# A change to a kernel

A Trainium2 kernel in Tile. Each change is traced through the code before it is run; then its result is given, and at the end why.

## The inputs

From the reference program:

~~~python
D_MODEL = 1024
BATCH = 1
SEQ = 1024
DEPTH = 1
DEC_BATCH = 8
DEC_SEQ = 4
PAST_LEN = 1024
PAGE_SIZE = 128
CHUNK = 128
A_GROUPS = 4
A_GROUP_DIM = 128
A_WIDTH = A_GROUPS * A_GROUP_DIM
HEAD_DIM = 64
KV_HEADS = 4
DIL_PAIRS = ((128, 1), (512, 4), (2048, 16))
N_DIL = len(DIL_PAIRS)
Q_HEADS = N_DIL * KV_HEADS
Q_W = Q_HEADS * HEAD_DIM
KV_W = KV_HEADS * HEAD_DIM
BAND = 128
MAX_WINDOW = 2048
C_WIDTH = 512
CONV_W = 3
D_FF = -(-(8 * D_MODEL) // (3 * 256)) * 256
EPS = 1e-6
SPLIT_SIZES = (A_WIDTH, A_WIDTH, Q_W, KV_W, KV_W, C_WIDTH, C_WIDTH, C_WIDTH, D_MODEL, D_MODEL, D_MODEL)
SPLIT_IDX = tuple(sum(SPLIT_SIZES[:i + 1]) for i in range(len(SPLIT_SIZES) - 1))
IN_W = sum(SPLIT_SIZES)
kernel_name = 'hybrid_gated_gmlp_dilated_conv_decoder_step'
_drawn_inputs = setup_inputs
def setup_inputs(seed: int = 0) -> dict:
    key = jax.random.key(seed)
    ks = jax.random.split(key, 24)
    f32 = jnp.float32
    def nrm(i, shape, scale):
        return jax.random.normal(ks[i], shape, f32) * scale
    win = min(MAX_WINDOW, PAST_LEN)
    return {
        'x_prompt': nrm(0, (BATCH, SEQ, D_MODEL), 1.0),
        'x_sample': nrm(1, (DEC_BATCH, DEC_SEQ, D_MODEL), 1.0),
        'cache_k_win': nrm(2, (DEPTH, DEC_BATCH, win, KV_HEADS, HEAD_DIM), 1.0),
        'cache_v_win': nrm(3, (DEPTH, DEC_BATCH, win, KV_HEADS, HEAD_DIM), 1.0),
        'state_conv': nrm(4, (DEPTH, DEC_BATCH, CONV_W - 1, C_WIDTH), 1.0),
        'g_pre_mix': 1.0 + nrm(5, (DEPTH, D_MODEL), 0.02),
        'g_post_mix': 1.0 + nrm(6, (DEPTH, D_MODEL), 0.02),
        'g_pre_ffn': 1.0 + nrm(7, (DEPTH, D_MODEL), 0.02),
        'g_post_ffn': 1.0 + nrm(8, (DEPTH, D_MODEL), 0.02),
        'w_in': nrm(9, (DEPTH, D_MODEL, IN_W), D_MODEL ** -0.5),
        'a_ln_g': 1.0 + nrm(10, (DEPTH, A_WIDTH), 0.02),
        'a_ln_b': nrm(11, (DEPTH, A_WIDTH), 0.02),
        'a_ws': nrm(12, (DEPTH, A_GROUPS, CHUNK, CHUNK), CHUNK ** -0.5),
        'a_bs': 1.0 + nrm(13, (DEPTH, A_GROUPS, CHUNK), 0.02),
        'c_conv_w': nrm(14, (DEPTH, CONV_W, C_WIDTH), CONV_W ** -0.5),
        'c_conv_b': nrm(15, (DEPTH, C_WIDTH), 0.02),
        'w_br_a': nrm(16, (DEPTH, A_WIDTH, D_MODEL), A_WIDTH ** -0.5),
        'w_br_b': nrm(17, (DEPTH, KV_W, D_MODEL), KV_W ** -0.5),
        'w_br_c': nrm(18, (DEPTH, C_WIDTH, D_MODEL), C_WIDTH ** -0.5),
        'b_gate': nrm(19, (DEPTH, 3 * D_MODEL), 0.02),
        'w_o': nrm(20, (DEPTH, D_MODEL, D_MODEL), D_MODEL ** -0.5),
        'w_ff_gate': nrm(21, (DEPTH, D_MODEL, D_FF), D_MODEL ** -0.5),
        'w_ff_up': nrm(22, (DEPTH, D_MODEL, D_FF), D_MODEL ** -0.5),
        'w_ff_down': nrm(23, (DEPTH, D_FF, D_MODEL), D_FF ** -0.5),
    }
def setup_inputs(seed=0):
    import zlib
    import numpy as np
    out = dict(_drawn_inputs(seed))
    spreads = {}
    factors = {'g_post_mix': 3.324,
     'g_pre_ffn': 3.443,
     'g_post_ffn': 56.138,
     'a_ln_g': 19.941,
     'a_ln_b': 20.26,
     'a_bs': 6.192,
     'c_conv_b': 4.378,
     'b_gate': 8.0}
    for name, (base, spread) in spreads.items():
        noise = np.random.default_rng([zlib.crc32(name.encode()), seed]).standard_normal(out[name].shape)
        drawn = base * np.exp(spread * noise) if base else spread * noise
        out[name] = jnp.asarray(drawn.astype(out[name].dtype))
    for name, factor in factors.items():
        out[name] = (out[name] * factor).astype(out[name].dtype)
    return out
~~~

## The kernel

This version passes the check below. Parts that the changes do not touch are left out, as marked.

~~~python
from contextlib import ExitStack, nullcontext
from itertools import chain
import concourse.bass as bass
import concourse.tile as tile
from concourse import mybir
from concourse._compat import with_exitstack
F32 = mybir.dt.float32
F32R = mybir.dt.float32r
AF = mybir.ActivationFunctionType
ALU = mybir.AluOpType
AX = mybir.AxisListType
P = 128
D = 1024
KD = D // P
TP = 1024
TS = 32
T = TP + TS
NB = 3
BW = T // NB
PB = (BW, BW, TP - 2 * BW)
LB = (slice(0, 384), slice(384, 768), slice(768, T))
LW = 384
QW = T // 4
QP = 288
H = 64
NKV = 4
AW = 512
# ... lines 28 to 31 left out
NEG = -1.0e30
REFETCH = 4
NKS = 672
SLOPES = [[2.0 ** (-8.0 * (g * NKV + h + 1) / 12.0) * DIL[g] for h in range(NKV)] for g in range(3)]
U_K, U_UA, U_Q, U_C, U_G = 0, 2, 6, 12, 24
U_BA, U_BC, U_BB = 48, 52, 56
U_O, U_FF = 58, 66
N_UNITS = U_FF + 3 * NF
# ... lines 40 to 51 stand in the diff
@with_exitstack
def tile_decoder_step(ctx: ExitStack, tc: tile.TileContext, i, o):
    nc = tc.nc
    SB, PS = bass.MemoryType.SB, bass.MemoryType.PSUM
    cp = ctx.enter_context(tc.tile_pool(name="cp", bufs=1))
    up = ctx.enter_context(tc.tile_pool(name="up", bufs=32))
    wp = ctx.enter_context(tc.tile_pool(name="wp", bufs=3))
# ... lines 59 to 65 stand in the diff
        serial[0] += 1
        return f"{s}_{serial[0]}"
    def U(dt=F32, w=T):
        return up.tile([P, w], dt, tag="U", name=nm("U"))
    def V(dt=F32):
        return vp.tile([P, T], dt, tag="V", name=nm("V"))
    banks = {"mm": 2, "s": 4, "t": 1, "o": 1}
    turn = [0]
    def psum(tag=None):
        if tag is None:
            turn[0] += 1
            tag = ("mm", "s", "s")[turn[0] % 3]
        return pp.tile([P, 512], F32, tag=tag, name=nm(tag), bufs=banks[tag])
    def norm_bank():
        return psum("t")
    def const(name, shape, src=None, dt=F32):
        t = cp.tile(shape, dt, tag=name, name=name)
        if src is not None:
            fill(t, src)
        return t
    def small(shape, tag, bufs=2, dt=F32):
        return sp.tile(shape, dt, tag=tag, name=nm(tag), bufs=bufs)
    def tmp(tag="ta"):
        return small([P, 2 * QW], tag, 3)
# ... lines 90 to 92 left out
    def split(x, hi, lo, eng=None):
        nc.scalar.copy(hi, x)
        (eng or nc.vector).tensor_tensor(out=lo, in0=x, in1=hi.bitcast(F32), op=ALU.subtract)
    as_written = [False]
# ... lines 97 to 99 left out
    def mm3(out, w, x, start, stop, onto=False):
        matmul(out, w[0], x[0], start=start, stop=False, skip_group_check=onto)
        matmul(out, w[0], x[1], start=False, stop=False, skip_group_check=onto)
        matmul(out, w[1], x[0], start=False, stop=stop, skip_group_check=onto)
    order = _unit_order()
    ready, fetched, pace = [], [0], [None]
    def load(n):
        raw = wp.tile([P, 1024], F32, tag="wr", name=nm("wr"), bufs=3)
        pace[0] = nc.sync.dma_start(out=raw, in_=i["w"][n])
        return raw
    def fill(out, in_):
        with tc.issue_after(pace[0].ins):
            nc.sync.dma_start(out=out, in_=in_)
    def fetch(n, spare=False, raw=None):
        raw = raw or load(n)
        if spare:
            kept = U_O <= n < U_O + REFETCH + 2
            hi, lo = (V(F32R) if kept else U(F32R))[:, :1024], (V(F32R) if n == U_O + REFETCH else U(F32R))[:, :1024]
        else:
            hi = wp.tile([P, 1024], F32R, tag="wh", name=nm("wh"), bufs=3)
            lo = wp.tile([P, 1024], F32R, tag="wl", name=nm("wl"), bufs=3)
        split(raw, hi, lo, nc.gpsimd if U_O <= n < U_O + KD and not spare else None)
        return hi, lo
    def ahead(n):
        while len(ready) < n and fetched[0] < len(order):
            m, spare = order[fetched[0]]
            ready.append((m, fetch(m, spare)))
            fetched[0] += 1
    def unit(n, more=1):
        ahead(1 + more)
        m, halves = ready.pop(0)
        assert m == n, (m, n)
        return halves
    def bs(b):
        return slice(b * BW, (b + 1) * BW)
# ... lines 135 to 142 left out
        ps = norm_bank()
# ... lines 144 to 159 left out
    G_PM, G_QM, G_PF, G_QF, V_BG, V_CW, V_CB = 0, 8, 16, 24, 32, 56, 68
    def vec(off):
        return vecs[:, off : off + 1]
    h_hi = [U(F32R) for _ in range(KD)]
    h_lo = [U(F32R) for _ in range(KD)]
    def load_blk(src, parts=1, ts=None):
        ts = ts or [U() for _ in range(3)]
# ... lines 167 to 174 left out
    def blk(ts, k):
        return ts[k // 3][:, (k % 3) * BW : (k % 3 + 1) * BW]
    def first_sums(xt):
        sums = []
        for q in range(2):
            ssum = small([P, LW], "ssum", 3)[:, :BW]
            for k in range(4 * q, 4 * q + 4):
                sq = ssum if k % 4 == 0 else tmp()[:, :BW]
                nc.scalar.activation(sq, blk(xt, k), AF.Square)
                if k % 4:
                    nc.vector.tensor_add(ssum, ssum, sq)
            sums.append(ssum)
        return sums
    def proj(w, b, ps):
        for k in range(KD):
            c = slice(k * P, (k + 1) * P)
            mm3(
                ps[:, :BW],
                (w[0][:, c], w[1][:, c]),
                (h_hi[k][:, bs(b)], h_lo[k][:, bs(b)]),
# ... lines 195 to 202 stand in the diff
    after = [last.ins]
# ... lines 204 to 212 stand in the diff
            nc.vector.scalar_tensor_tensor(
                out=lo, in0=x, scalar=vec(G_PM + k), in1=hi.bitcast(F32), op0=ALU.mult, op1=ALU.subtract
# ... lines 215 to 220 stand in the diff
    for k in range(KD):
        if k % 4 == 0:
            cs = slice(k * P, (k + 4) * P)
            nc.sync.dma_start(out=raw[0][:, cs], in_=i["w"][U_K][:, cs])
        nc.sync.dma_start(out=blk(xts[0], k), in_=i["xT"][0][:, k, :])
    raw += [load(U_K + 1), load(U_UA)]
    w4 = [[wp.tile([P, 1024], F32R, tag=t, name=nm(t), bufs=3) for t in ("wh", "wl")]]
# ... lines 228 to 234 stand in the diff
    for b in (1, 2):
        load_blk(i["xT"][b], KD, xts[b])
    for b in range(NB):
# ... lines 238 to 253 stand in the diff
    def wv_half(c):
        wv = []
        for k2 in range(KD // 2):
            raw = wp.tile([P, 1024], F32, tag="wr", name=nm("wr"), bufs=3)
            nc.sync.dma_start(out=raw[:, : 2 * HV], in_=i["wv"][c, k2])
            hi, lo = U(F32R), U(F32R)
            split(raw[:, : 2 * HV], hi[:, : 2 * HV], lo[:, : 2 * HV])
            for q in range(2):
                wv.append((hi[:, q * HV : (q + 1) * HV], lo[:, q * HV : (q + 1) * HV]))
        return wv
    hs = wp.tile([P, 1024], F32R, tag="wh", name=nm("wh"), bufs=3)
    nc.vector.memset(hs.bitcast(F32), 0.0)
    for k in range(KD):
        nc.vector.tensor_copy(hs[:, k * P + 32 : k * P + 64], h_hi[k][:, TP:].bitcast(F32))
        nc.vector.tensor_copy(hs[:, k * P + 64 : k * P + 96], h_lo[k][:, TP:].bitcast(F32))
    kS = const("kS", [P, 2, TS])
    for f in range(2):
        nc.vector.tensor_copy(kS[:, f], kT[f][:, TP:])
    v_dram = dp.tile([TP, 256], F32, tag="v_dram", name="v_dram")
    v_smp = const("v_smp", [TS, 256])
    gv = [U(F32, 1024) for _ in range(5)]
    def gvt(n):
        return gv[n // 2][:, (n % 2) * AW : (n % 2 + 1) * AW]
    mv = const("mv", [P, 9, 2])
    nc.vector.memset(mv, 1.0)
    def va_stats(n, rows):
        st = small([P, 6], "bst")
# ... lines 281 to 296 stand in the diff
        if c:
            v_nat += [U(F32, 1024), U(F32, 1024)]
        for n in range(8):
            tk = slice(n * P, (n + 1) * P)
            ps = psum()
            for k in range(KD):
                nc.tensor.matmul(ps[:, :HV], h_hi[k][:, tk], wv[k][0], start=k == 0, stop=False)
# ... lines 304 to 315 stand in the diff
            if n != 3:
                continue
            ps = psum()
            for k in range(KD):
                nc.tensor.matmul(ps[:96, :HV], hs[:, k * P + 32 : k * P + 128], wv[k][0], start=k == 0, stop=False)
                nc.tensor.matmul(ps[:96, :HV], hs[:, k * P : k * P + 96], wv[k][1], start=False, stop=k == KD - 1)
            lowp = tmp()[:TS, :HV]
            nc.scalar.copy(lowp, ps[32:64, :HV])
            sm = tmp()[:TS, :HV]
            nc.vector.tensor_add(sm, ps[:TS, :HV], lowp)
            lowp2 = tmp()[:TS, :HV]
# ... lines 327 to 336 stand in the diff
    bsb = wsT[:, AW : 2 * AW]
    with tc.issue_after(mark.ins):
        nc.scalar.dma_start(out=ln_g[:, :AW], in_=i["ln"][0:1, :].partition_broadcast(P))
        nc.scalar.dma_start(out=ln_g[:, AW : 2 * AW], in_=i["ln"][1:2, :].partition_broadcast(P))
        nc.scalar.dma_start(out=bsb, in_=i["ln"][2:3, :].partition_broadcast(P))
        nc.scalar.dma_start(out=wsT[:, :AW], in_=i["wsT"])
    wsS = const("wsS", [TS, 4 * TS], i["wsS"])
    nc.gpsimd.affine_select(
        out=wsT[:, :AW],
        in_=wsT[:, :AW],
        pattern=[[0, 4], [1, P]],
        compare_op=ALU.is_ge,
        fill=0.0,
# ... lines 350 to 352 left out
    nc.gpsimd.affine_select(
        out=wsS,
        in_=wsS,
        pattern=[[0, 4], [1, TS]],
        compare_op=ALU.is_ge,
        fill=0.0,
        base=0,
        channel_multiplier=-1,
    )
    for f in range(2, 4):
        w = unit(U_UA + f)
        u = U()
# ... lines 365 to 372 stand in the diff
    nc.vector.reciprocal(rs9, rs9)
    for n in range(9):
        r = P if n < 8 else TS
        x = gvt(n)[:r]
        nc.vector.tensor_scalar(
            out=x, in0=x, scalar1=mv[:r, n, 0:1], scalar2=rs9[:r, n : n + 1], op0=ALU.subtract, op1=ALU.mult
        )
        nc.vector.tensor_mul(x, x, ln_g[:r, :AW])
        nc.vector.tensor_add(x, x, ln_g[:r, AW : 2 * AW])
    nc.scalar.dma_start(out=o["av"], in_=gvt(8)[:TS])
    outs = dp.tile([10, P, T], F32, tag="outs", name="outs")
    for f in range(4):
        u = uT[f]
        fs = slice(f * P, (f + 1) * P)
        for half in range(2):
            ps = psum("s")
# ... lines 389 to 394 left out
            nc.vector.tensor_tensor(out=pv, in0=pv, in1=bb, op=ALU.add)
            uh = u[:, half * 512 : (half + 1) * 512]
            nc.vector.tensor_tensor(out=uh, in0=ps, in1=uh, op=ALU.mult)
        ps = psum("s")
        nc.tensor.matmul(
            ps[:, :TS], gvt(8)[:TS, fs], wsS[:, f * TS : (f + 1) * TS], start=True, stop=True
        )
        pv = ps[:, :TS].rearrange("p (b t) -> p b t", t=4)
        bb = bsb[:, f * P : f * P + 4].unsqueeze(1).to_broadcast([P, 8, 4])
        nc.vector.tensor_tensor(out=pv, in0=pv, in1=bb, op=ALU.add)
        nc.vector.tensor_tensor(out=u[:, TP:], in0=ps[:, :TS], in1=u[:, TP:], op=ALU.mult)
        nc.scalar.dma_start(out=outs[f], in_=u)
    qs = const("qs", [P, 2, 8, 32])
    nc.gpsimd.memset(qs, 0.0)
    st_dram = dp.tile([TP, 3, 8], F32, tag="st_dram", name="st_dram")
# ... lines 410 to 422 stand in the diff
        qT = U(F32, TP)
        for b in range(NB):
            ps = psum("mm")
            proj(w, b, ps)
            regroup(qT, ps, g, b)
            if b == 2:
# ... lines 429 to 441 stand in the diff
    for g in range(3):
        if g == 0:
            kg, vg = kT, v_nat
        else:
            kg = [U(F32, TP), U(F32, TP)]
            for f in range(2):
                d = DIL[g]
                nc.gpsimd.tensor_copy(
                    kg[f].rearrange("p (c a) -> p c a", c=d),
                    kT[f][:, :TP].rearrange("p (a c) -> p c a", c=d),
# ... lines 452 to 470 left out
        for hp in range(2):
# ... lines 472 to 475 left out
            bias = U()[:, :512].rearrange("p (h k) -> p h k", h=2)
# ... lines 477 to 498 left out
            for n in range(8):
# ... lines 500 to 502 left out
                k0 = (n - nk + 1) * P
                if n % 2 == 0:
                    pss = [psum("s"), psum("s")]
                pt = tmp()[:, :512].rearrange("p (h k) -> p h k", h=2)
                nmax = small([P, 2], "nmax", 4)
                for h in range(2):
                    hs_ = slice(h * 64, (h + 1) * 64)
# ... lines 510 to 517 left out
                    nc.vector.tensor_tensor_reduce(
# ... lines 519 to 521 left out
                        scale=1.0,
# ... lines 523 to 530 left out
                for h in range(2):
                    sc = pt[:, h, : nk * P]
                    nc.scalar.activation(
# ... lines 534 to 536 left out
                        bias=nmax[:, h : h + 1],
# ... lines 538 to 578 left out
        for _ in range(3):
# ... lines 580 to 632 left out
    def branch_in(o0, nk, raw=V):
        xs = []
        for k in range(nk):
            t = raw()
            fill(t, outs[o0 + k])
            hi, lo = U(F32R), U(F32R)
            split(t, hi, lo)
            xs.append((hi, lo))
        return xs
    def mix_groups():
# ... lines 643 to 659 left out
        for g in range(3):
            dst = den if g == 0 else dtmp
# ... lines 662 to 671 left out
        for half in range(2):
# ... lines 673 to 679 left out
        for hp in range(2):
            for g in range(3):
                for half in range(2):
# ... lines 683 to 692 left out
                    n0 = half * 512 // d
                    src = oT[g][hp].rearrange("p (c a) -> p a c", c=d)[:, n0 : n0 + 512 // d, :]
                    psv = ps.rearrange("p (a c) -> p a c", c=d)
                    dst = ob[hp][:, half * 512 : (half + 1) * 512]
# ... lines 697 to 706 left out
    def sample_sum():
# ... lines 708 to 726 left out
        for g in range(3):
            dst = dsum if g == 0 else dt2
# ... lines 729 to 732 left out
        for g in range(3):
            nc.vector.tensor_tensor(out=wv4[:, :, g, :], in0=wv4[:, :, g, :], in1=dsum, op=ALU.mult)
        yield
        tp = psum("t")
        nc.tensor.transpose(tp[:, :4], ws, ident[:4, :4])
        rS = small([P, 4], "rS", 1)
        nc.vector.tensor_copy(rS, tp[:, :4])
        for hp in range(2):
            yield
            ps = psum("t")
            for bg in range(2):
                se = hp * 2 + bg
                nc.vector.scalar_tensor_tensor(
                    out=oS[:, se, :], in0=oS[:, se, :], scalar=rS[:, se : se + 1], in1=hmask, op0=ALU.mult, op1=ALU.mult
                )
                nc.tensor.matmul(ps[:, bg * 16 : bg * 16 + 16], oS[:, se, :], selS, start=True, stop=True)
            obs = small([P, TS], "obs")
            nc.scalar.copy(obs, ps[:, :TS])
            nc.scalar.dma_start(out=outs[4 + hp][:, TP:], in_=obs)
# ... lines 752 to 758 stand in the diff
        nc.vector.tensor_copy(convo[:, f, 0:2], z[:, TP - 2 : TP])
        nc.vector.tensor_copy(convo[:, f, 2:18].rearrange("p (b t) -> p b t", t=2), zs[:, :, 4:6])
        yield
        y = V()
        cw = [vec(V_CW + 3 * f + t) for t in range(3)]
        cb_ = vec(V_CB + f)
        nc.vector.tensor_scalar(
            out=y[:, :TP], in0=z[:, :TP], scalar1=cw[2], scalar2=cb_, op0=ALU.mult, op1=ALU.add
        )
        ys = y[:, TP:].rearrange("p (b t) -> p b t", t=4)
        nc.vector.tensor_scalar(
            out=ys, in0=zs[:, :, 2:6], scalar1=cw[2], scalar2=cb_, op0=ALU.mult, op1=ALU.add
        )
        for s in (1, 2):
            nc.vector.scalar_tensor_tensor(
                out=y[:, s:TP], in0=z[:, : TP - s], scalar=cw[2 - s], in1=y[:, s:TP], op0=ALU.mult, op1=ALU.add
            )
            nc.vector.scalar_tensor_tensor(
                out=ys, in0=zs[:, :, 2 - s : 6 - s], scalar=cw[2 - s], in1=ys, op0=ALU.mult, op1=ALU.add
            )
            yield
        nc.vector.tensor_mul(y, y, yb)
        nc.scalar.dma_start(out=outs[6 + f], in_=y)
        if f == 3:
            nc.scalar.dma_start(out=o["conv"], in_=convo)
        yield
    attn = chain(mix_groups(), *(sample_set(se) for se in range(4)), sample_sum())
    taps = iter(())
# ... lines 787 to 792 stand in the diff
            w = unit(U_C + 3 * f + q)
# ... lines 794 to 822 stand in the diff
        nk = len(xs)
        for k in range(nk):
            c = ((j % (KD // nk)) * nk + k) * P
            mm3(
                ps, (w[0][:, c : c + P], w[1][:, c : c + P]), (xs[k][0][:, ts], xs[k][1][:, ts]),
                k == 0, k == nk - 1,
            )
        dst, s = mg[j][:, ts], sig[:, ts]
# ... lines 831 to 856 stand in the diff
    for q in range(4):
        merge(KD - 1, qs_(q), sig, wbr, xs)
        mx_hi.append([U(F32R), U(F32R)])
        mx_lo.append([U(F32R), U(F32R)])
        for j in range(KD):
            split(mg[j][:, qs_(q)], qblk(mx_hi[q], j), qblk(mx_lo[q], j))
    x1_dram = dp.tile([P, KD, T], F32, tag="x1_dram", name="x1_dram")
    mixes, held, squares = [None] * 4, [], [None]
    def wo_mm(q, f0, f1):
        if f0 == 0:
            mixes[q] = [U(), U()], [U(), U()], tmp("tb")
            first = qblk(mixes[q - 1][0] if q else mx_hi[0], 0)[:, :1].bitcast(F32)
            for t in (*mixes[q][0], *mixes[q][1]):
                nc.gpsimd.tensor_copy(t[:, :1], first)
            for c in range(2):
                nc.sync.dma_start(out=mixes[q][1][c], in_=i["xQ"][q, c])
        mix, _, ssum = mixes[q]
        for f in range(f0, f1):
            if q == 0 or f < REFETCH:
                w = unit(U_O + f)
                if f >= REFETCH:
                    held.append(w)
            else:
                w = held[f - REFETCH]
            ps = psum()[:, :QW]
            for k in range(KD):
                c = slice(k * P, (k + 1) * P)
                mm3(ps, (w[0][:, c], w[1][:, c]), (qblk(mx_hi[q], k), qblk(mx_lo[q], k)), k == 0, k == KD - 1)
            nc.scalar.activation(qblk(mix, f), ps, AF.Copy, scale=vec(G_QM + f))
            if f % 2 == 0:
                squares[0] = tmp() if f else ssum
            sq = squares[0]
            nc.scalar.activation(sq[:, f % 2 * QW : (f % 2 + 1) * QW], ps, AF.Square)
            if f % 2 and f > 1:
                nc.vector.tensor_add(ssum, ssum, sq)
    def folded(s):
        nc.vector.tensor_add(s[:, :QW], s[:, :QW], s[:, QW:])
        return s[:, :QP]
# ... lines 895 to 905 stand in the diff
        r = rstd(folded(ssum))
        s2 = None
        for c in range(2):
            by_token(mix[c], r)
            nc.vector.tensor_add(mix[c], mix[c], x[c])
            for h in range(2):
                sq = tmp() if s2 else tmp("tb")
                nc.scalar.activation(sq, mix[c][:, 2 * h * QW : 2 * (h + 1) * QW], AF.Square)
                if s2:
                    nc.vector.tensor_add(s2, s2, sq)
                else:
                    s2 = sq
            yield
        for c in range(2):
            nc.scalar.dma_start(
                out=x1_dram[:, 4 * c : 4 * c + 4, qs_(q)], in_=mix[c].rearrange("p (f t) -> p f t", f=4)
            )
        s2 = folded(s2)
        yield
        yield
        r = rstd(s2)
        for c in range(2):
            v = x[c].rearrange("p (f t) -> p f t", f=4)
            nc.vector.tensor_tensor(
                out=v, in0=mix[c].rearrange("p (f t) -> p f t", f=4),
                in1=r[:, :QW].unsqueeze(1).to_broadcast([P, 4, QW]), op=ALU.mult,
            )
            for f in range(4 * c, 4 * c + 4):
# ... lines 934 to 1044 stand in the diff
        todo = [wo_norm(q)]
    def as_is(f):
        r = raw_unit(U_FF + f)
        hi = V(F32R)[:, :1024] if f > 1 else ring("wh")
        lo = V(F32R)[:, :1024] if f == 3 else ring("wl")
        split(r, hi, lo)
        return hi, lo
    def quarter(w, q, a):
        for half in range(2):
# ... lines 1054 to 1069 stand in the diff
        firsts.append((w, a))
        for q in range(3):
            quarter(w, q, a)
# ... lines 1073 to 1080 stand in the diff
    for _ in todo[0]:
        pass
    a = U()
    gate_up(DIRECT, w, (0,), a)
# ... lines 1085 to 1095 stand in the diff
    acc = [U() for _ in range(KD)]
    mid.close()
    pd = ctx.enter_context(tc.tile_pool(name="pd", bufs=8, space=PS, reuse_waits="tile"))
    def bank():
        return pd.tile([P, 512], F32, tag="bank", name=nm("bank"), bufs=8)
    norm_bank = bank
    def down_in(f):
        t = U()
        nc.sync.dma_start(out=t, in_=a_dram[f])
        return t, raw_unit(U_FF + 3 * f + 2)
    def down_parts(t, r):
        a, w = (U(F32R), U(F32R)), (ring("wh"), ring("wl"))
        split(r, *w)
        split(t, *a)
        return a, w
    def ff_down(aa, ws, f, ts):
        c = slice(f * P, (f + 1) * P)
# ... lines 1113 to 1139 left out
    def finish(b, r, f0, f1):
        ts = LB[b]
# ... lines 1142 to 1149 left out
    for b, ts in enumerate(LB):
        w = ts.stop - ts.start
        before, sums = sums, [small([P, LW], "ssum", 3)[:, :w]]
# ... lines 1153 to 1176 left out
def _shape_constants(np):
# ... lines 1178 to 1181 left out
    bias = np.full((6, P, 2, 2 * P), NEG)
# ... lines 1183 to 1206 left out
    for hp in range(2):
        for bg in range(2):
            for j in range(4):
                for g in range(3):
                    for h in range(2):
                        for t in range(4):
# ... lines 1213 to 1215 left out
                            row = np.full(NKS, NEG)
# ... lines 1217 to 1316 left out
~~~

## The check

Each version is built for the chip and then run in the instruction-level simulator with its race detector on. The run must end, and the outputs must be finite and agree with the reference within bounds. A version can fail by a data race, a semaphore race, a deadlock, NaN or inf, wrong values, a read of memory that it has not written, or a refusal by the build. The simulator fills memory that was never written with NaN and refuses most reads of bytes that still belong to an earlier tile. Tile gives a tile its slot at its first write; tiles of one tag take their slots in the order in which the code first writes them, while other ready work may be reordered; a deadlock over slots is found when the kernel is built.

## Change 1, to the kernel above

~~~diff
--- before.py
+++ after.py
@@ -40,12 +40,7 @@
 def _unit_order():
     n = [(u, False) for u in range(U_G)]
     n[U_UA + 1] = (U_UA + 1, True)
-    for br, u0 in enumerate((U_BA, U_BC)):
-        for j in range(KD):
-            n.append((U_G + br * 8 + j, False))
-            if j % 2 == 0:
-                n.append((u0 + j // 2, False))
-    n += [(u, False) for u in (U_G + 16, U_BB, *range(U_G + 17, U_G + 21), U_BB + 1, *range(U_G + 21, U_G + 24))]
+    n += [(u, False) for u in (U_G, U_G + 1, *range(U_BA, U_O))]
     n += [(U_O + f, f >= REFETCH) for f in range(KD)]
     n += [(U_O + f, False) for f in range(REFETCH)] * 3
     return n
@@ -59,7 +54,8 @@
     sp = ctx.enter_context(tc.tile_pool(name="sp", bufs=2))
     front = ExitStack()
     vp = front.enter_context(tc.tile_pool(name="vp", bufs=3))
-    pp = front.enter_context(tc.tile_pool(name="pp", bufs=2, space=PS))
+    banked = ExitStack()
+    pp = banked.enter_context(tc.tile_pool(name="pp", bufs=2, space=PS))
     dp = ctx.enter_context(tc.tile_pool(name="dp", bufs=1, space=bass.MemoryType.DRAM))
     serial = [0]
     def nm(s):
@@ -195,8 +191,6 @@
                 k == 0,
                 k == KD - 1,
             )
-    def scaled(out, ps, b):
-        nc.vector.tensor_tensor(out=out, in0=ps[:, :BW], in1=rb[:, bs(b)], op=ALU.mult)
     kT = [V(), V()]
     uT = [U(), U()]
     rb = V()
@@ -204,9 +198,9 @@
     def then(f, *args):
         with tc.issue_after(after[0]):
             return f(*args)
-    def scale_in(b, xt, k0, k1):
+    def scale_in(xt, k0, k1):
         for k in range(k0, k1):
-            x, hi, lo = blk(xt, k), h_hi[k][:, bs(b)], h_lo[k][:, bs(b)]
+            x, hi, lo = blk(xt, k), h_hi[k][:, bs(0)], h_lo[k][:, bs(0)]
             with tc.issue_after(after[0]):
                 last = nc.scalar.activation(hi, x, AF.Copy, scale=vec(G_PM + k))
             after[0] = last.ins
@@ -215,6 +209,20 @@
             )
     def rows_norm(b, xt):
         rstd(*then(first_sums, xt), out=rb[:, bs(b)], soon=False)
+    h_dram = dp.tile([P, KD, T], F32, tag="h_dram", name="h_dram")
+    def normed(b, xt):
+        for k in range(KD):
+            x = blk(xt, k)
+            nc.vector.scalar_tensor_tensor(
+                out=x, in0=x, scalar=vec(G_PM + k), in1=rb[:, bs(b)], op0=ALU.mult, op1=ALU.mult
+            )
+            split(x, h_hi[k][:, bs(b)], h_lo[k][:, bs(b)])
+        for q in range(3):
+            n = min(3, KD - 3 * q)
+            nc.scalar.dma_start(
+                out=h_dram[:, 3 * q : 3 * q + n, bs(b)],
+                in_=xt[q][:, : n * BW].rearrange("p (f t) -> p f t", f=n),
+            )
     xts = [[U() for _ in range(3)] for _ in range(NB)]
     claim(*xts[1], *xts[2])
     raw = [wp.tile([P, 1024], F32, tag="wr", name=nm("wr"), bufs=3)]
@@ -228,7 +236,7 @@
     for k in range(0, KD, 4):
         cs = slice(k * P, (k + 4) * P)
         then(split, raw[0][:, cs], w4[0][0][:, cs], w4[0][1][:, cs])
-        scale_in(0, xts[0], k, k + 4)
+        scale_in(xts[0], k, k + 4)
     for q, (m, spare) in enumerate(order[1:4]):
         w4.append(then(fetch, m, spare, raw[q + 1] if q < 2 else None))
     fetched[0] = 4
@@ -238,16 +246,23 @@
         pss = [psum() for _ in range(4)]
         for f in range(2):
             proj(w4[f], b, pss[f])
-        rows_norm(b, xts[b])
+        if b == 0:
+            rows_norm(0, xts[0])
         if b < NB - 1:
-            scale_in(b + 1, xts[b + 1], 0, KD)
+            rows_norm(b + 1, xts[b + 1])
+            normed(b + 1, xts[b + 1])
         for f in range(2, 4):
             proj(w4[f], b, pss[f])
         for f in range(4):
-            dst = (kT[f] if f < 2 else uT[f - 2])[:, bs(b)]
-            scaled(dst, pss[f], b)
+            dst, ps = (kT[f] if f < 2 else uT[f - 2])[:, bs(b)], pss[f][:, :BW]
+            if b == 0:
+                nc.vector.tensor_tensor(out=dst, in0=ps, in1=rb[:, bs(0)], op=ALU.mult)
+                ps = dst
+            elif f < 2:
+                nc.vector.tensor_copy(dst, ps)
             if f >= 2:
-                nc.scalar.activation(dst, dst, AF.Gelu_apprx_tanh)
+                nc.scalar.activation(dst, ps, AF.Gelu_apprx_tanh)
+    normed(0, xts[0])
     for f in range(2):
         nc.scalar.dma_start(out=o["kT"][f * P : (f + 1) * P, :], in_=kT[f])
     HV = (AW + 256) // 2
@@ -281,16 +296,6 @@
         nc.vector.bn_stats(out=st[:rows], in_=gvt(n)[:rows])
         nc.vector.bn_aggr(out=mv[:rows, n, :], in_=st[:rows])
     ident = const("ident", [P, P], i["ident"])
-    rc = const("rc", [P, 9])
-    row = tmp()[:8, : 2 * P]
-    nc.scalar.dma_start(out=row[:, :P], in_=rb[:1, :TP].rearrange("o (n t) -> o n t", n=8))
-    ps = psum("t")
-    nc.tensor.transpose(ps[:, :8], row[:, :P], ident[:8, :8])
-    nc.tensor.transpose(ps[:TS, 8:9], rb[:1, TP:], ident[:1, :1])
-    nc.vector.tensor_copy(rc[:, :8], ps[:, :8])
-    nc.vector.tensor_copy(rc[:TS, 8:], ps[:TS, 8:9])
-    def rcol(n):
-        return rc[: min(P, T - n * P), n : n + 1]
     v_nat, mark = [], None
     for c in range(2):
         wv = wv_half(c)
@@ -304,12 +309,12 @@
                 nc.tensor.matmul(ps[:, :HV], h_hi[k][:, tk], wv[k][1], start=False, stop=False)
                 nc.tensor.matmul(ps[:, :HV], h_lo[k][:, tk], wv[k][0], start=False, stop=k == KD - 1)
             if c == 0:
-                nc.scalar.activation(gvt(n)[:, :HV], ps[:, :HV], AF.Gelu_apprx_tanh, scale=rcol(n))
+                nc.scalar.activation(gvt(n)[:, :HV], ps[:, :HV], AF.Gelu_apprx_tanh)
             else:
-                gelu = nc.scalar.activation(gvt(n)[:, HV:], ps[:, : AW - HV], AF.Gelu_apprx_tanh, scale=rcol(n))
+                gelu = nc.scalar.activation(gvt(n)[:, HV:], ps[:, : AW - HV], AF.Gelu_apprx_tanh)
                 mark = mark or gelu
                 vt = v_nat[n // 4][:, (n % 4) * 256 : (n % 4 + 1) * 256]
-                nc.vector.tensor_scalar(out=vt, in0=ps[:, AW - HV : HV], scalar1=rcol(n), scalar2=None, op0=ALU.mult)
+                nc.vector.tensor_copy(vt, ps[:, AW - HV : HV])
                 va_stats(n, P)
                 nc.scalar.dma_start(out=o["v"][tk, :], in_=vt)
                 nc.scalar.dma_start(out=v_dram[tk, :], in_=vt)
@@ -327,10 +332,10 @@
             nc.scalar.copy(lowp2, ps[64:96, :HV])
             nc.vector.tensor_add(sm, sm, lowp2)
             if c == 0:
-                nc.scalar.activation(gvt(8)[:TS, :HV], sm, AF.Gelu_apprx_tanh, scale=rcol(8))
+                nc.scalar.activation(gvt(8)[:TS, :HV], sm, AF.Gelu_apprx_tanh)
             else:
-                nc.scalar.activation(gvt(8)[:TS, HV:], sm[:, : AW - HV], AF.Gelu_apprx_tanh, scale=rcol(8))
-                nc.vector.tensor_scalar(out=v_smp, in0=sm[:, AW - HV :], scalar1=rcol(8), scalar2=None, op0=ALU.mult)
+                nc.scalar.activation(gvt(8)[:TS, HV:], sm[:, : AW - HV], AF.Gelu_apprx_tanh)
+                nc.vector.tensor_copy(v_smp, sm[:, AW - HV :])
     va_stats(8, TS)
     nc.scalar.dma_start(out=o["v"][TP:, :], in_=v_smp)
     ln_g, wsT = U(), U()
@@ -365,8 +370,7 @@
         for b in range(NB):
             ps = psum()
             proj(w, b, ps)
-            scaled(u[:, bs(b)], ps, b)
-            nc.scalar.activation(u[:, bs(b)], u[:, bs(b)], AF.Gelu_apprx_tanh)
+            nc.scalar.activation(u[:, bs(b)], ps[:, :BW], AF.Gelu_apprx_tanh)
         uT.append(u)
     rs9 = const("rs9", [P, 9])
     nc.scalar.activation(rs9, mv[:, :, 1], AF.Sqrt, bias=eps_t, scale=1.0)
@@ -410,13 +414,12 @@
     oT = [[None, None] for _ in range(3)]
     def regroup(dst, ps, g, b):
         d, n0, n = DIL[g], b * BW, PB[b]
-        nc.vector.scalar_tensor_tensor(
+        nc.vector.tensor_scalar(
             out=dst[:, :TP].rearrange("p (c a) -> p c a", c=d)[:, :, n0 // d : (n0 + n) // d],
             in0=ps[:, :n].rearrange("p (a c) -> p c a", c=d),
-            scalar=H ** -0.5,
-            in1=rb[:, n0 : n0 + n].rearrange("p (a c) -> p c a", c=d),
+            scalar1=H ** -0.5,
+            scalar2=None,
             op0=ALU.mult,
-            op1=ALU.mult,
         )
     def queries(g, hp):
         w = unit(U_Q + g * 2 + hp)
@@ -429,13 +432,12 @@
                 smp = ps[:, PB[2] : BW].rearrange("p (b t) -> p b t", t=4)
                 for h in range(2):
                     hs_ = slice(h * 64, (h + 1) * 64)
-                    nc.vector.scalar_tensor_tensor(
+                    nc.vector.tensor_scalar(
                         out=qs[hs_, hp, :, g * 8 + h * 4 : g * 8 + h * 4 + 4],
                         in0=smp[hs_],
-                        scalar=H ** -0.5,
-                        in1=rb[hs_, TP:].rearrange("p (b t) -> p b t", t=4),
+                        scalar1=H ** -0.5,
+                        scalar2=None,
                         op0=ALU.mult,
-                        op1=ALU.mult,
                     )
         return qT
     nextq = queries(0, 0)
@@ -752,7 +754,6 @@
     cst = const("cst", [P, 4, 8, 2], i["cst"])
     convo = const("convo", [P, 4, 18])
     def conv(f, z, yb):
-        nc.vector.tensor_mul(z, z, rb)
         zs = small([P, 8, 6], "zs")
         nc.vector.tensor_copy(zs[:, :, 0:2], cst[:, f])
         nc.vector.tensor_copy(zs[:, :, 2:6], z[:, TP:].rearrange("p (b t) -> p b t", t=4))
@@ -787,6 +788,118 @@
     def tick():
         next(taps, None)
         next(attn, None)
+    sets = [[None] * 8, [None] * 8]
+    def qs_(q):
+        return slice(q * QW, (q + 1) * QW)
+    def put(n, x, s):
+        hi, lo = U(F32R), U(F32R)
+        split(x, hi, lo)
+        sets[s][n] = [(hi[:, qs_(k)], lo[:, qs_(k)]) for k in range(4)]
+    def halves(s, b11, b21, b12, b22):
+        def sub(out, a, b):
+            nc.vector.tensor_tensor(out=out, in0=a, in1=b, op=ALU.subtract)
+        sub(b12, b12, b11)
+        sub(b22, b22, b12)
+        yield
+        sub(b11, b22, b11)
+        sub(b21, b21, b22)
+        put(2, b22, s)
+        yield
+        put(3, b11, s)
+        put(4, b12, s)
+        yield
+        put(5, b21, s)
+        yield
+    turns, wx = {"wr": 0, "wh": 0, "wl": 0}, None
+    def ring(tag, dt=F32R):
+        turns[tag] += wx is not None
+        if turns[tag] % 4 == 1:
+            return wx.tile([P, 1024], dt, tag=tag + "x", name=nm(tag), bufs=1)
+        return wp.tile([P, 1024], dt, tag=tag, name=nm(tag), bufs=3)
+    def pair():
+        return pf.tile([P, 1024], F32, tag="pair", name=nm("pair"), bufs=4)
+    def raw_unit(n):
+        t = ring("wr", F32)
+        pace[0] = nc.sync.dma_start(out=t, in_=i["w"][n])
+        return t
+    def halved(n0, n1, spare):
+        r0, r1 = raw_unit(n0), raw_unit(n1)
+        a, b = slice(0, 512), slice(512, 1024)
+        out = {}
+        def parts(n, x, tiles, c):
+            hi, lo = tiles[0][:, c], tiles[1][:, c]
+            split(x, hi, lo)
+            out[n] = hi, lo
+        def total(out, x, y, op):
+            nc.vector.tensor_tensor(out=out, in0=x, in1=y, op=op)
+        t = ring("wh"), ring("wl")
+        parts(0, r0[:, a], t, a)
+        s1 = tmp("tb")[:, :512]
+        total(s1, r1[:, a], r1[:, b], ALU.add)
+        total(r1[:, a], r0[:, a], r1[:, a], ALU.subtract)
+        total(r0[:, a], s1, r0[:, a], ALU.subtract)
+        parts(2, r0[:, a], t, b)
+        t = ring("wh"), ring("wl")
+        parts(1, r0[:, b], t, a)
+        parts(3, r1[:, a], t, b)
+        total(r0[:, b], r0[:, b], r0[:, a], ALU.subtract)
+        h1 = spare(F32R)
+        split(s1, h1[:, a], h1[:, b])
+        out[4] = h1[:, a], h1[:, b]
+        t = ring("wh"), ring("wl")
+        parts(5, r1[:, b], t, a)
+        parts(6, r0[:, b], t, b)
+        return out
+    def banks_for(ss):
+        return psum() if len(ss) == 1 else pair()
+    def product(ps, w, n, ss, start=True):
+        for e, s in enumerate(ss):
+            out = ps[:, e * 512 : e * 512 + QW]
+            for k in range(4):
+                c = slice(k * P, (k + 1) * P)
+                mm3(out, (w[n][0][:, c], w[n][1][:, c]), sets[s][n][k], start and k == 0, k == 3, onto=not start)
+    def by_set(x, ss):
+        return x.rearrange("p (s h t) -> p s h t", s=2, h=2)[:, ss[0] : ss[0] + len(ss)]
+    def seven(w, ss, c11, c22, c21, c12):
+        n = len(ss)
+        def view(ps):
+            return ps.rearrange("p (s t) -> p s t", s=n)[:, :, :QW]
+        def e(tag):
+            return tmp(tag).rearrange("p (s t) -> p s t", s=2)[:, :n]
+        def add(out, ps, y):
+            nc.vector.tensor_tensor(out=out, in0=view(ps), in1=y, op=ALU.add)
+        p1, u2, u3 = e("ta"), e("tb"), e("ta")
+        A, B = banks_for(ss), banks_for(ss)
+        product(A, w, 0, ss)
+        nc.scalar.copy(p1, view(A))
+        product(B, w, 2, ss)
+        add(u2, B, p1)
+        product(A, w, 1, ss, start=False)
+        c11(view(A))
+        C, E = banks_for(ss), banks_for(ss)
+        product(C, w, 3, ss)
+        add(u3, C, u2)
+        product(E, w, 4, ss)
+        t22 = c22(None)
+        t22 = e("tb") if t22 is None else t22
+        add(t22, E, u3)
+        c22(t22)
+        product(C, w, 5, ss, start=False)
+        c21(view(C), u2)
+        product(E, w, 6, ss, start=False)
+        c12(view(E), u2, t22)
+    def left(gen):
+        for _ in gen:
+            pass
+    def quarters(s):
+        ts = []
+        for q in (2 * s, 2 * s + 1):
+            for c in range(2):
+                t = (V if q == 2 and c else U)()
+                fill(t.rearrange("p (f t) -> p f t", f=4), h_dram[:, 4 * c : 4 * c + 4, qs_(q)])
+                ts.append(t)
+        return ts
+    others = iter(())
     for f in range(4):
         z, yb = U(), U()
         for q, dst in enumerate((z, yb)):
@@ -794,29 +907,75 @@
             for b in range(NB):
                 ps = psum("mm")
                 proj(w, b, ps)
-                scaled(dst[:, bs(b)], ps, b)
+                nc.scalar.copy(dst[:, bs(b)], ps[:, :BW])
                 tick()
-        if f == 3:
-            xs_a = branch_in(0, 4, U)
+                if f == 3:
+                    next(others, None)
         w = unit(U_C + 3 * f + 2)
         for b in range(NB):
             ps = psum("mm")
             proj(w, b, ps)
             nc.vector.tensor_tensor(out=z[:, bs(b)], in0=ps[:, :BW], in1=z[:, bs(b)], op=ALU.mult)
             tick()
+        left(taps)
         taps = conv(f, z, yb)
+        if f == 2:
+            left(attn)
+            others = halves(0, *quarters(0))
+    left(others)
+    sig_dram = dp.tile([24, P, T], F32, tag="sig_dram", name="sig_dram")
+    def bias_of(u):
+        return vec(V_BG + (u if u < 8 else u + 8 if u < 16 else u - 8))
+    def sigmoid(out, ps, u):
+        nc.scalar.activation(out, ps, AF.Sigmoid, bias=bias_of(u))
+    for s in range(2):
+        even, odd = qs_(2 * s), qs_(2 * s + 1)
+        sets[s][0] = [(h_hi[k][:, even], h_lo[k][:, even]) for k in range(4)]
+        sets[s][1] = [(h_hi[k][:, even], h_lo[k][:, even]) for k in range(4, KD)]
+        sets[s][6] = [(h_hi[k][:, odd], h_lo[k][:, odd]) for k in range(4, KD)]
+    as_written[0] = True
+    for u in range(2):
+        sig, w = V(), unit(U_G + u)
+        for b in range(NB):
+            ps = psum()
+            proj(w, b, ps)
+            sigmoid(sig[:, bs(b)], ps[:, :BW], u)
+            if u == 0 and b == 0:
+                left(taps)
+                others = halves(1, *quarters(1))
+            next(others, None)
+        nc.scalar.dma_start(out=sig_dram[u], in_=sig)
+    left(others)
+    banked.close()
+    mid = ExitStack()
+    pf = mid.enter_context(tc.tile_pool(name="pf0", bufs=4, space=PS, reuse_waits="tile"))
+    def gates(w, u, ss, a0, a1):
+        v0, v1 = by_set(a0, ss), by_set(a1, ss)
+        def add(out, ps, u2, u):
+            nc.vector.tensor_tensor(out=out, in0=ps, in1=u2, op=ALU.add)
+            sigmoid(out, out, u)
+        def c22(t):
+            if t is not None:
+                sigmoid(t, t, u + 1)
+            return v1[:, :, 1]
+        seven(
+            w, ss, lambda ps: sigmoid(v0[:, :, 0], ps, u), c22,
+            lambda ps, u2: add(v1[:, :, 0], ps, u2, u + 1),
+            lambda ps, u2, t: add(v0[:, :, 1], ps, u2, u),
+        )
+    for u in range(2, 24, 2):
+        w = halved(U_G + u, U_G + u + 1, V)
+        a0, a1 = V(), V()
+        gates(w, u, (0, 1), a0, a1)
+        nc.scalar.dma_start(out=sig_dram[u], in_=a0)
+        nc.scalar.dma_start(out=sig_dram[u + 1], in_=a1)
+    mid.close()
+    banked = ExitStack()
+    pp = banked.enter_context(tc.tile_pool(name="pp1", bufs=2, space=PS, reuse_waits="tile"))
     mg = []
-    def gate_block(w, sig, v, b):
-        ps = psum()
-        proj(w, b, ps)
-        s = sig[:, bs(b)]
-        scaled(s, ps, b)
-        nc.scalar.activation(s, s, AF.Sigmoid, bias=vec(V_BG + v))
-    def gate(u, v):
-        sig, w = V(), unit(u)
-        for b in range(NB):
-            gate_block(w, sig, v, b)
-            tick()
+    def gated(u):
+        sig = V()
+        fill(sig, sig_dram[u])
         return sig
     def merge(j, ts, sig, w, xs, first=False):
         ps = psum()[:, : ts.stop - ts.start]
@@ -831,26 +990,26 @@
         nc.vector.tensor_tensor(out=dst if first else s, in0=ps, in1=s, op=ALU.mult)
         if not first:
             nc.vector.tensor_add(dst, dst, s)
-    for br, (o0, u0, v0) in enumerate(((0, U_BA, 0), (6, U_BC, 16))):
-        xs = branch_in(o0, 4) if br else xs_a
+    xs = branch_in(0, 4, U)
+    for br, (o0, u0) in enumerate(((0, U_BA), (6, U_BC))):
+        if br:
+            xs = branch_in(o0, 4, U)
         for j in range(KD):
-            sig = gate(U_G + br * 8 + j, v0 + j)
+            sig = gated(br * 8 + j)
             if j % 2 == 0:
                 wbr = unit(u0 + j // 2)
             if br == 0:
                 mg.append(U())
             for b in range(NB):
                 merge(j, bs(b), sig, wbr, xs, br == 0)
-    xs = branch_in(4, 2)
+    xs = branch_in(4, 2, U)
     for j in range(KD):
-        sig = gate(U_G + 16 + j, 8 + j)
+        sig = gated(16 + j)
         if j % 4 == 0:
             wbr = unit(U_BB + j // 4)
         if j < KD - 1:
             for b in range(NB):
                 merge(j, bs(b), sig, wbr, xs)
-    def qs_(q):
-        return slice(q * QW, (q + 1) * QW)
     def qblk(ts, k):
         return ts[k // 4][:, (k % 4) * QW : (k % 4 + 1) * QW]
     mx_hi, mx_lo = [], []
@@ -895,11 +1054,6 @@
     def by_token(x, r):
         v = x.rearrange("p (f t) -> p f t", f=4)
         nc.vector.tensor_tensor(out=v, in0=v, in1=r[:, :QW].unsqueeze(1).to_broadcast([P, 4, QW]), op=ALU.mult)
-    sets = [[None] * 8, [None] * 8]
-    def put(n, x, s):
-        hi, lo = U(F32R), U(F32R)
-        split(x, hi, lo)
-        sets[s][n] = hi, lo
     def wo_norm(q):
         mix, x, ssum = mixes[q]
         yield
@@ -934,111 +1088,34 @@
                 nc.scalar.activation(qblk(x, f), qblk(x, f), AF.Copy, scale=vec(G_PF + f))
             put(((0, 1), (7, 6))[q % 2][c], x[c], q // 2)
             yield
-    def halves(s):
-        (b11, b21), (b12, b22) = mixes[2 * s][1], mixes[2 * s + 1][1]
-        def sub(out, a, b):
-            nc.vector.tensor_tensor(out=out, in0=a, in1=b, op=ALU.subtract)
-        sub(b12, b12, b11)
-        sub(b22, b22, b12)
-        put(2, b22, s)
-        yield
-        sub(b11, b22, b11)
-        put(3, b11, s)
-        yield
-        put(4, b12, s)
-        yield
-        sub(b21, b21, b22)
-        put(5, b21, s)
-        yield
     def part(*gens):
         for g in gens:
             if next(g, 1) is None:
                 return
-    turns, wx = {"wr": 0, "wh": 0, "wl": 0}, None
-    def ring(tag, dt=F32R):
-        turns[tag] += wx is not None
-        if turns[tag] % 4 == 1:
-            return wx.tile([P, 1024], dt, tag=tag + "x", name=nm(tag), bufs=1)
-        return wp.tile([P, 1024], dt, tag=tag, name=nm(tag), bufs=3)
-    def pair():
-        return pf.tile([P, 1024], F32, tag="pair", name=nm("pair"), bufs=4)
-    def raw_unit(n):
-        t = ring("wr", F32)
-        nc.sync.dma_start(out=t, in_=i["w"][n])
-        return t
-    def halved(n0, n1):
-        r0, r1 = raw_unit(n0), raw_unit(n1)
-        a, b = slice(0, 512), slice(512, 1024)
-        def both(x):
-            hi, lo = ring("wh"), ring("wl")
-            split(x, hi, lo)
-            return (hi[:, a], lo[:, a]), (hi[:, b], lo[:, b])
-        def put(out, x, y, op):
-            nc.vector.tensor_tensor(out=out, in0=x, in1=y, op=op)
-        a11, a12 = both(r0)
-        s1 = tmp("tb")[:, :512]
-        put(s1, r1[:, a], r1[:, b], ALU.add)
-        put(r1[:, a], r0[:, a], r1[:, a], ALU.subtract)
-        put(r0[:, a], s1, r0[:, a], ALU.subtract)
-        put(r0[:, b], r0[:, b], r0[:, a], ALU.subtract)
-        s2, s4 = both(r0)
-        h1 = U(F32R)
-        split(s1, h1[:, a], h1[:, b])
-        s3, a22 = both(r1)
-        return a11, a12, s2, s3, (h1[:, a], h1[:, b]), a22, s4
-    def banks_for(ss):
-        return psum() if len(ss) == 1 else pair()
-    def product(ps, w, n, ss, start=True):
-        for e, s in enumerate(ss):
-            out = ps[:, e * 512 : e * 512 + QW]
-            for k in range(4):
-                c = slice(k * P, (k + 1) * P)
-                x = [t[:, k * QW : (k + 1) * QW] for t in sets[s][n]]
-                mm3(out, (w[n][0][:, c], w[n][1][:, c]), x, start and k == 0, k == 3, onto=not start)
-    def view(ps, ss):
-        return ps.rearrange("p (s t) -> p s t", s=len(ss))[:, :, :QW]
     a_dram = dp.tile([NF, P, T], F32, tag="a_dram", name="a_dram")
     def gate_up(f, w, ss, a):
-        n = len(ss)
-        av = a.rearrange("p (s h t) -> p s h t", s=2, h=2)[:, ss[0] : ss[0] + n]
-        def e(tag):
-            return tmp(tag).rearrange("p (s t) -> p s t", s=2)[:, :n]
-        def add(out, ps, y):
-            nc.vector.tensor_tensor(out=out, in0=view(ps, ss), in1=y, op=ALU.add)
-        p1, u2, u3, t22 = e("ta"), e("tb"), e("ta"), e("tb")
-        A, B = banks_for(ss), banks_for(ss)
-        product(A, w, 0, ss)
-        nc.scalar.copy(p1, view(A, ss))
-        product(B, w, 2, ss)
-        add(u2, B, p1)
-        product(A, w, 1, ss, start=False)
-        nc.scalar.activation(av[:, :, 0], view(A, ss), AF.Silu)
-        C, E = banks_for(ss), banks_for(ss)
-        product(C, w, 3, ss)
-        add(u3, C, u2)
-        product(E, w, 4, ss)
-        add(t22, E, u3)
-        product(C, w, 5, ss, start=False)
-        t21 = e("ta")
-        add(t21, C, u2)
-        nc.vector.tensor_tensor(out=av[:, :, 0], in0=t21, in1=av[:, :, 0], op=ALU.mult)
-        product(E, w, 6, ss, start=False)
-        add(av[:, :, 1], E, u2)
-        nc.scalar.activation(av[:, :, 1], av[:, :, 1], AF.Silu)
-        nc.vector.tensor_tensor(out=av[:, :, 1], in0=t22, in1=av[:, :, 1], op=ALU.mult)
+        av = by_set(a, ss)
+        def up(ps, u2):
+            t = tmp("ta").rearrange("p (s t) -> p s t", s=2)[:, : len(ss)]
+            nc.vector.tensor_tensor(out=t, in0=ps, in1=u2, op=ALU.add)
+            nc.vector.tensor_tensor(out=av[:, :, 0], in0=t, in1=av[:, :, 0], op=ALU.mult)
+        def gate(ps, u2, t22):
+            nc.vector.tensor_tensor(out=av[:, :, 1], in0=ps, in1=u2, op=ALU.add)
+            nc.scalar.activation(av[:, :, 1], av[:, :, 1], AF.Silu)
+            nc.vector.tensor_tensor(out=av[:, :, 1], in0=t22, in1=av[:, :, 1], op=ALU.mult)
+        seven(w, ss, lambda ps: nc.scalar.activation(av[:, :, 0], ps, AF.Silu), lambda t: None, up, gate)
     def spill(f, a):
         nc.scalar.dma_start(out=a_dram[f], in_=a)
     DIRECT = 2
-    as_written[0] = True
     todo = []
-    def tick():
+    def tock():
         for g in todo:
             if next(g, 1) is None:
                 return
     for q in range(4):
         for f in range(KD):
             wo_mm(q, f, f + 1)
-            tick()
+            tock()
         for g in todo:
             for _ in g:
                 pass
@@ -1054,16 +1131,15 @@
             ps = psum()[:, :QW]
             for k in range(KD):
                 c = slice(k * P, (k + 1) * P)
-                x = sets[q // 2][((0, 1), (7, 6))[q % 2][k // 4]]
-                t = slice(k % 4 * QW, (k % 4 + 1) * QW)
-                mm3(ps, (w[half][0][:, c], w[half][1][:, c]), (x[0][:, t], x[1][:, t]), k == 0, k == KD - 1)
+                x = sets[q // 2][((0, 1), (7, 6))[q % 2][k // 4]][k % 4]
+                mm3(ps, (w[half][0][:, c], w[half][1][:, c]), x, k == 0, k == KD - 1)
             if half:
                 nc.vector.tensor_tensor(out=a[:, qs_(q)], in0=ps, in1=a[:, qs_(q)], op=ALU.mult)
             else:
                 nc.scalar.activation(a[:, qs_(q)], ps, AF.Silu)
-            tick()
+            tock()
     firsts = []
-    todo.append(halves(0))
+    todo.append(halves(0, *mixes[0][1], *mixes[1][1]))
     for f in range(DIRECT):
         w = as_is(3 * f), as_is(3 * f + 1)
         a = U()
@@ -1073,8 +1149,8 @@
     for g in todo:
         for _ in g:
             pass
-    todo = [halves(1)]
-    w = halved(U_FF + 3 * DIRECT, U_FF + 3 * DIRECT + 1)
+    todo = [halves(1, *mixes[2][1], *mixes[3][1])]
+    w = halved(U_FF + 3 * DIRECT, U_FF + 3 * DIRECT + 1, U)
     for f, (v, a) in enumerate(firsts):
         quarter(v, 3, a)
         spill(f, a)
@@ -1085,11 +1161,12 @@
     gate_up(DIRECT, w, (1,), a)
     spill(DIRECT, a)
     front.close()
+    banked.close()
     wx = ctx.enter_context(tc.tile_pool(name="wx", bufs=1, reuse_waits="tile"))
     mid = ExitStack()
     pf = mid.enter_context(tc.tile_pool(name="pf", bufs=4, space=PS, reuse_waits="tile"))
     for f in range(DIRECT + 1, NF):
-        w = halved(U_FF + 3 * f, U_FF + 3 * f + 1)
+        w = halved(U_FF + 3 * f, U_FF + 3 * f + 1, U)
         a = U()
         gate_up(f, w, (0, 1), a)
         spill(f, a)
~~~

### Trace

1. Hunks in order.
- `_unit_order`: after unit 23 come 24, 25, then 48..57, then the U_O units.
- `pp` moves from `front` to a new stack `banked`.
- `scaled` goes; `scale_in` serves block 0 only.
- New `h_dram` and `normed(b, xt)`.
- The block loop calls `rows_norm`/`normed` for block b+1, and `normed(0, ...)` after the loop.
- `rc`/`rcol` go; the V, gelu, query and conv scalings by `rb` go.
- `sets`, `halves`, `ring`, `halved`, `product` and `seven` move up and are generalised; `halved` takes its h1 tile from `spare`.
- The conv loop starts `halves(0, *quarters(0))`.
- `sig_dram`, pool `pf0` and the gate loop are new; then `pp1`, and `gated` reads the sigmoids back.
- `branch_in` uses U; `tick` becomes `tock` in the tail; `gate_up` goes through `seven`.

2. Is every column of h scaled exactly once? Block 0 is first written unscaled by `scale_in(xts[0], ...)`; its four projections at b=0 are multiplied by `rb[:, bs(0)]`. Blocks 1 and 2 are written by `normed`, after `rows_norm(b + 1, ...)` has filled that slice of `rb`. K then takes `tensor_copy`, and uT takes gelu from `ps`. After the loop `normed(0, xts[0])` rewrites h for block 0; Tile orders it behind the b=0 matmuls. `hs` and `wv` use come later in the code. Every dropped factor (v, gelu, regroup, qs, z, yb) reads only later h. In conv the product used `rb` twice and now neither is needed.

3. `normed` stores 3, 3 and 2 k-blocks: `n = min(3, KD - 3*q)` gives 3, 3, 2, matching `blk` with BW=352. `quarters` reads `h_dram[:, 4c:4c+4, qs_(q)]`, 264 columns, into [P,1056] viewed as 4×264. All three blocks, 1056 columns, have been stored. `h_dram` is a pool tile, so the read waits for the stores.

4. U slots at the front: h 16, xts 9, uT 2, spare unit U_UA+1 2, that is 29 of 32. xts[0] now lives until `normed(0)` and its store, neither of which needs a further U slot. `wv_half` and `gv` then wait for xts releases that do come.

5. Prefetch against the ring. `unit(U_G + 1)` runs `ahead(2)`, which fetches U_BA and holds one wh and one wl slot through the whole gate loop. Does `halved` then starve, since it wants three of each? Its first pair holds parts 0 and 2, the second 1 and 3, the third 5 and 6. `seven` runs products 0, 2, 1, 3, 4, 5, 6. With two free slots the first two pairs are written, products 0 and 2 run, the first pair is released, and the third takes its slot before product 5. On the next trip the first pair takes the second pair's slot after product 3. In the middle trips the same rotation holds, and after the last one U_BA is popped. Products 0 and 2 need nothing from the third pair, so no cycle exists. The last line, `parts(6, r0[:, b], ...)`, is not needed earlier.

6. wr: U_BA's raw slot frees at its split; r0 and r1 of one trip fit in three. V in the gate loop: h1, a0, a1, first written in that order (h1 in `halved`, a0 in `c11`, a1 in `add(t22, ...)`); the next h1 takes the previous one after product 4. `ta` has p1 and u3, `tb` has s1 and u2, three slots each.

7. U at the second `halves`. Is 32 exceeded? h 16, set 0's four puts 8, quarters(1) three U and one V: 27. put(2) makes 29, b22 frees: 28. put(3) 30, b11 frees: 29. put(4) 31, b12 frees: 30. put(5) of b21, the V tile, makes exactly 32. That needs conv 3's z and yb gone: `left(taps)` stands directly before `quarters(1)`. The gate loop takes no U, since `halved(..., V)`. At f=3 the load is 16 + 4 conv tiles + 4 quarters + growing puts, under 32, with `left(attn)` done first.

8. V around there: sig for u=0, conv's y, b21, then sig for u=1. The fourth waits for y or sig 0, whose only last readers are DMAs. kT and `rb` are past their last printed reads.

9. Strassen indices. Old order was a11, a12, s2, s3, s1, a22, s4; new `out` keys 0..6 match, and part 1 is split before r0's b half becomes s4. Set 0 is k 0..3 of the even quarter, 1 its k 4..7, 6 the odd quarter's k 4..7, as `put(((0, 1), (7, 6))...)` has. `halves` receives b11, b21, b12, b22 in the order `quarters` returns; moving `sub(b21, b21, b22)` earlier reads the same b22. Outputs: c11 r0 even, c22 r1 odd, c21 r1 even, c12 r0 odd, in both `gates` and `gate_up`. All four quarters of a0 and a1 get written.

10. Bias: `bias_of` gives 0..7, 16..23, 8..15, equal to the old v0 values 0, 16, 8 for branches 0, 1, 2. `gated(br*8+j)` and `gated(16+j)` follow the unit numbers; sig_dram rows 0, 1 come from the u<2 loop and 2..23 from pairs.

11. PSUM. `pp` uses 2+4+1+1 = 8 banks; `pf0` uses 4 pairs, 8 banks, after `banked.close()`; then `pp1`. Does anything call `psum` while `pf0` is open? `ss` is (0, 1), so `banks_for` gives `pair()`; attn, taps and others are drained. Each pair's two outputs start at 0 and 512, in separate banks. Product 0 sets the bits that product 1, with start False, adds to; the Trainium skill's PSUM page states that a flagless matmul adds where the bit is set and that reads change no bits, so the copy of `view(A)` between them is harmless. Each DVE op there has one PSUM input. Pool reuse rests on `reuse_waits="tile"`, already used for `pf`.

12. `as_written[0] = True` moves up; the body of `matmul` is left out. If it pins matmuls to code order, the order in step 5 already suffices, and `halved` has no matmuls of its own.

13. Tail: `as_is` holds wh for units 0, 1 and wl for 0, 1, 4 while the first FFN `halved` is written; its pairs wait for `quarter(v, 3, a)`, which does not read them. s1 depends on r1 only, so h1's U slot is taken in order. `pace` set in `raw_unit` affects only later fills on the same sync queue. `front.close()` still frees vp before `wx`.

14. No suspicion led to a failure. The riskiest point is the slot pressure in steps 5 and 7: ring slots with U_BA parked, closed by `parts(2, r0[:, a], t, b)` sharing the first pair, and U at exactly 32, closed by `left(taps)` and the V tile in `quarters`. Should it fail after all, a slot deadlock found at the build would be likeliest. The forecast is a pass.

Verdict before the run: it passes the check (chance of passing: 75 in 100).

### Result

The version passed the check.

## Why change 1 passed

A near version deadlocked:

~~~text
DeadlockException: Deadlock detected!
Tile U_720_4769 (needed by I-4771, InstTensorTensor from kernel.py::91) is waiting for a slot of tag 'U' of pool 'up' (bufs=32); all of that tag's slots are held by U_10_91, U_11_92, U_12_93, U_13_94, U_14_95, U_15_96, U_16_97, U_17_98, U_2_83, U_3_84, U_4_85, U_5_86, U_672_4362, U_673_4363, U_676_4398, U_677_4399, U_679_4430, U_680_4431, U_685_4469, U_686_4470, U_6_87, U_703_4660, U_706_4668, U_707_4669, U_709_4699, U_710_4700, U_712_4729, U_713_4730, U_719_4768, U_7_88, U_8_89, U_9_90.
[cut]
~~~

From that version to this one:

~~~diff
--- before.py
+++ after.py
@@ -801,12 +801,12 @@
         sub(b12, b12, b11)
         sub(b22, b22, b12)
+        yield
+        sub(b11, b22, b11)
+        sub(b21, b21, b22)
         put(2, b22, s)
         yield
-        sub(b11, b22, b11)
         put(3, b11, s)
-        yield
         put(4, b12, s)
         yield
-        sub(b21, b21, b22)
         put(5, b21, s)
         yield
@@ -896,5 +896,5 @@
         for q in (2 * s, 2 * s + 1):
             for c in range(2):
-                t = U()
+                t = (V if q == 2 and c else U)()
                 fill(t.rearrange("p (f t) -> p f t", f=4), h_dram[:, 4 * c : 4 * c + 4, qs_(q)])
                 ts.append(t)
~~~

A tight place is the U count while `halves(1, *quarters(1))` runs. Held there are 16 h tiles and the 8 tiles of set 0's four puts. `left(taps)` directly before frees conv 3's z and yb.

In this version `t = (V if q == 2 and c else U)()` puts one quarter, the one at q=2, c=1 (b21), into V. Three U quarters make 27. put(2) gives 29, then 28 once b22 goes; put(3) 30, then 29; put(4) 31, then 30; put(5) exactly 32 of `bufs=32`.

The near version had all four quarters in U, by its line `t = U()`. Its holders at the deadlock, when only one quarter was left, are U_2 to U_17 (16), four pairs from U_672 to U_686 (8), then U_703, then the pairs U_706/707, U_709/710, U_712/713, and U_719. That is 32. U_720, written by a TensorTensor, waits: likely the `lo` of put(5), with U_719 its `hi` and U_703 b21. `split` must still read b21 to write that `lo`, so b21 cannot be released and a 33rd slot is needed.

The rule, from the message and the code: a split needs its source, `hi` and `lo` live together. Moving b21 to V takes one off the U peak.

On a chip. No chip run of this version is shown, and a pass in the simulator leaves that open.

The trace in hindsight. The forecast was right. Step 7 decided it: its 27, 29, 28, 30, 29, 31, 30, 32 recounts correctly, and it names both `left(taps)` and the V tile as what keeps it there. The near version's held list confirms the count with one more U tile. 

The pass settles step 5's doubt about the ring with U_BA parked, and that the V tags in step 8 do not deadlock. Step 8 rested on printed reads of kT and `rb` only, and step 12 on the unseen body of `matmul`.

To carry over. When a change keeps more tiles of one tag alive across a chain of splits, count the peak at the last split with its source, `hi` and `lo` all held, and check which tag each source takes its slot from.
